# Transformer block with convolution-attention mixer, gated feed-forward and two layer norms

A Trainium2 kernel in raw Bass, and a series of changes to it. Each change is traced through the code, then its result is given.

The kernel runs one transformer block on 1024 rows of width 1024, with a separate instruction stream for each engine and explicit semaphores as the only ordering between engines. Each weight tile is loaded by the sync engine, copied to a float32r high part by the scalar engine and given a low part by gpsimd, and the tensor engine forms each product with these weights from three matmuls per contraction tile: high by high, high by low and low by high. A loop over four key-value heads computes the mixer, after which come an output projection, a first layer norm by channel, and a loop over eleven groups of feed-forward columns. In the last group the tensor engine transposes the residual into PSUM row block by row block and accumulates the down projection on top. The vector, scalar and gpsimd engines then normalise each row block in `raw_b` or `raw_d`, and the sync engine stores it.

## The inputs

The reference program's inputs, by name, type and shape:

~~~text
x: float32 [1, 1024, 1024]
w_in: float32 [1, 1024, 6656]
conv_w: float32 [1, 3, 1024]
attn_sinks: float32 [1, 16]
w_out: float32 [1, 1024, 1024]
ln1_g: float32 [1, 1024]
ln1_b: float32 [1, 1024]
w_gate: float32 [1, 1024, 2816]
w_up: float32 [1, 1024, 2816]
w_down: float32 [1, 2816, 1024]
ln2_g: float32 [1, 1024]
ln2_b: float32 [1, 1024]
~~~

## The kernel

This version passes the check below. Parts that the changes do not touch are left out, as marked.

~~~python
from contextlib import ExitStack
import numpy as np
import concourse.bass as bass
from concourse import mybir
F32 = mybir.dt.float32
F32R = mybir.dt.float32r
ALU = mybir.AluOpType
ACT = mybir.ActivationFunctionType
AX_X = mybir.AxisListType.X
P = 128
D = 1024
S = 1024
DT = D // P
HALF = 512
HD = 64
NQ, NKV = 16, 4
G = NQ // NKV
NB = S // P
DFF = 2816
FT = DFF // P
NG = FT // 2
ALPHA = 2.0 ** 0.25
EPS = 1e-5
NEG = -1e30
SCALE = HD ** -0.5
COL_Q, COL_K, COL_V = 0, D, D + NKV * HD
COL_CB = COL_V + NKV * HD
COL_CC, COL_CH, COL_GC, COL_GA = (COL_CB + D * n for n in (1, 2, 3, 4))
PRO_TILES = 4
TILES = [("q", 0), ("q", 1), ("ga", 0), ("ga", 1)] + [(x, j) for j in (0, 1) for x in ("cc", "ch", "gc", "cb")]
PRO_UNITS = [(0, 0), (1, 0), (0, 1), (1, 1), (2, 0), (2, 1), (3, 0), (3, 1)]
NT = len(TILES)
IN_TILES = PRO_TILES + NKV * NT
OUT_TILES = 2 * DT
COLS = {"q": COL_Q, "ga": COL_GA, "cc": COL_CC, "ch": COL_CH, "cb": COL_CB, "gc": COL_GC}
# ... lines 36 to 48 left out
STEPS = head_schedule()
WARM = [26, 4, 4, 4, 0]
LAST = [("unit", 0), ("rows", 0), ("unit", 1), ("silu", 0), ("rows", 1), ("unit", 2), ("rows", 2), ("unit", 3),
        ("silu", 1)] + [("rows", i) for i in range(3, NB)]
SOFT = 8
def turned(n, kb):
    return 0 if n == 0 else 2 * n - 1 + kb
NTURN = 2 * NB - 1
def build(nc, x, w_in, conv_w, sinks, w_out, ln1_g, ln1_b, w_gate, w_up, w_down, ln2_g, ln2_b, out):
    ctx = ExitStack()
    with ctx:
        def sem(name):
            return ctx.enter_context(nc.semaphore(name))
        def sb(stack, name, shape, dt=F32):
            return stack.enter_context(nc.sbuf_tensor(name, shape, dt))
        def sb_apart(name, first, between):
            whole = sb(ctx, name, [P, 2 * DT * P + P], F32R)
            slot = DT * P + between // 4
            both = whole[:, first // 4:first // 4 + 2 * slot].rearrange("p (s r) -> p s r", s=2)
            return both[:, :, 0:DT * P].rearrange("p s (t c) -> p s t c", c=P)
        act_hi = sb(ctx, "act_hi", [P, DT, S], F32R)
        act_lo = sb(ctx, "act_lo", [P, DT, S], F32R)
        res = sb(ctx, "res", [P, DT, S])
        raw = sb(ctx, "raw", [P, 2, DT, P])
        w_hi = sb_apart("w_hi", 64, 64)
        w_lo = sb_apart("w_lo", 192, 128)
        ident = sb(ctx, "ident", [P, P])
        mean_of = sb(ctx, "mean_of", [P, P])
        cw = sb(ctx, "cw", [P, DT, 3])
        snk = sb(ctx, "snk", [P, NQ])
        lng = sb(ctx, "lng", [P, DT])
        lnb = sb(ctx, "lnb", [P, DT])
        std = sb(ctx, "std", [P, NB // 2])
        inv = sb(ctx, "inv", [P, NB // 2])
        eps = sb(ctx, "eps", [P, 1])
        bn = sb(ctx, "bn", [P, 2, 2, 6])
        mv = sb(ctx, "mv", [P, 2, 2])
        neg_mean = sb(ctx, "neg_mean", [P, 2])
        std2 = sb(ctx, "std2", [P, 2])
        inv2 = sb(ctx, "inv2", [P, 2])
        sb(ctx, "line_up", [P, 120 + 64])
        with ExitStack() as st:
            q_st = sb(st, "q_st", [P, G, S], F32R)
            pt_hi = sb(st, "pt_hi", [P, 2, G * P], F32R)
            pt_lo = sb(st, "pt_lo", [P, 2, G * P], F32R)
            prob = sb(st, "prob", [P, G, 2 * P])
            ks_hi = sb(st, "ks_hi", [P, S], F32R)
            ks_lo = sb(st, "ks_lo", [P, S], F32R)
            vs = sb(st, "vs", [P, NB, 2 * HD], F32R)
            bias = sb(st, "bias", [P, G, 2 * P])
            negdist = sb(st, "negdist", [P, 2 * P])
            mask = sb(st, "mask", [P, 2 * P])
            ccs = sb(st, "ccs", [P, S])
# ... lines 102 to 120 left out
            acc = sb(st, "acc", [P, HALF])
            sq_acc = sb(st, "sq_acc", [P, 2, HALF])
            sq = sb(st, "sq", [P, 2, HALF])
        ln2_rows = sb(late, "ln2_rows", [P, 2, D])
        sb(late, "spare", [P, HALF])
        raw_b = sb(late, "raw_b", [P, 2, DT, P])
        with ExitStack() as st:
            m_hi, m_lo = [], []
            for h in range(2):
                m_hi.append(sb(st, f"m_hi{h}", [P, DT, HALF], F32R))
                m_lo.append(sb(st, f"m_lo{h}", [P, DT, HALF], F32R))
        with ExitStack() as st:
            w_hi_b = sb(st, "w_hi_b", [P, 2, DT, P], F32R)
            w_lo_b = sb(st, "w_lo_b", [P, 2, DT, P], F32R)
            wd_hi = sb(st, "wd_hi", [P, 2, D], F32R)
            wd_lo = sb(st, "wd_lo", [P, 2, D], F32R)
            raw_d = sb(st, "raw_d", [P, 2, D])
            hid_hi = sb(st, "hid_hi", [P, 2, S], F32R)
            hid_lo = sb(st, "hid_lo", [P, 2, S], F32R)
            tanh_g = sb(st, "tanh_g", [P, 2, HALF])
            hid = sb(st, "hid", [P, 2, HALF])
        ps = ctx.enter_context(nc.psum_tensor("ps", [P, 8, HALF], F32))
        SCORE, TURN, OUT = 3, 5, 7
        scores_ps = ps[:, SCORE:SCORE + 2, :].rearrange("p b (g k) -> p (b g) k", k=2 * P)
        x_in = [sem(f"x_in{i}") for i in range(NB)]
        params_in = sem("params_in")
        w_in_s = [sem(f"w_landed{i}") for i in range(2)]
        tables = sem("tables")
# ... lines 149 to 160 left out
        m_hi_s, m_lo_s, xsum_s = sem("m_hi_done"), sem("m_lo_done"), sem("x_sum_done")
        out_s, res_s = sem("out_unit_done"), sem("res_tile_done")
        acc_s, cen_s, sq_s = sem("channel_sum_step"), sem("centred"), sem("squared")
        even_s, odd_s, stat_s = sem("even_squares_step"), sem("odd_squares_step"), sem("stat_done")
        std_s, inv_s, norm_s = sem("std_done"), sem("inverse_done"), sem("normalised")
        n_hi_s, n_lo_s, scaled_s = sem("norm_hi_done"), sem("norm_lo_done"), sem("residual_scaled")
        fw_in = [sem(f"ffn_w_landed{i}") for i in range(6)]
        fw_hi_s, fw_lo_s = sem("ffn_w_hi_done"), sem("ffn_w_lo_done")
        f_s, d_s = sem("gate_up_unit_done"), sem("down_unit_done")
        silu_s, hid_s, add_s = sem("silu_act_step"), sem("hidden_step"), sem("down_added")
        rows_in = sem("ln2_rows_in")
        ot_s, bn_s, std2_s, inv2_s = sem("rows_turned"), sem("row_stats_step"), sem("row_std_done"), sem("row_inverse_done")
        rcen_s, rgam_s, rout_s = sem("rows_centred"), sem("rows_scaled"), sem("rows_done")
        last_s = sem("last_half_row_done")
        stored = [sem(f"stored{i}") for i in range(4)]
        block = ctx.enter_context(nc.Block())
        def half(h):
            return slice(h * HALF, (h + 1) * HALF)
        def blk(n):
            return slice(n * P, (n + 1) * P)
        def fp(ap):
            return ap.bitcast(F32)
        def unit_bank(u):
            return u % 3
        def consumed(k, u):
# ... lines 186 to 196 left out
        def ffn_raw(s):
            return raw_b[:, s] if s < 2 else raw[:, s - 2] if s < 4 else raw_d[:, s - 4]
        def ffn_hi(s):
            return w_hi_b[:, s] if s < 2 else w_hi[:, s - 2] if s < 4 else wd_hi[:, s - 4]
        def ffn_lo(s):
            return w_lo_b[:, s] if s < 2 else w_lo[:, s - 2] if s < 4 else wd_lo[:, s - 4]
        def out_slot(v):
            return 4 + v % 2 if v in (10, 11, 14, 15) else 2 + v % 2
        def out_slot_free(v):
            return v - 1 if v < 10 else DT if v < 12 else v - 3
        def out_hi(v):
            hi = ffn_hi(out_slot(v))
            return hi if v not in (10, 11, 14, 15) else hi.rearrange("p (t c) -> p t c", c=P)
        def out_lo(v):
            lo = ffn_lo(out_slot(v))
            return lo if v not in (10, 11, 14, 15) else lo.rearrange("p (t c) -> p t c", c=P)
        OB = 4
        MEAN, VAR, INV = 6, 7, 5
        ROW_BANKS = [4, 6, 4, 6, 0, 2, 4, 6]
        def row_out(i):
            return raw_b[:, i % 4].rearrange("p t c -> p (t c)") if i % 4 < 2 else raw_d[:, i % 4 - 2]
        def row_banks(i):
            return ps[:, ROW_BANKS[i]:ROW_BANKS[i] + 2, :]
        @block.sync
        def _(sp):
            def load_w(tile_slot, w, col):
                src = w[0, :, bass.ds(col, P)].rearrange("(t p) c -> p t c", p=P)
                sp.dma_start(raw[:, tile_slot], src).then_inc(w_in_s[tile_slot], 16)
            for i in range(NB):
                sp.dma_start(xs[:, i, :], x[0, blk(i), :]).then_inc(x_in[i], 16)
                if i in (0, 3):
                    load_w(i // 3, w_in, COL_V + P * (i // 3))
            with nc.allow_non_contiguous_dma(reason="per-channel parameters, loaded once"):
                sp.dma_start(snk[:], sinks[0:1, :].partition_broadcast(P)).then_inc(params_in, 16)
                for t in range(3):
                    sp.dma_start(cw[:, :, t], conv_w[0, t].rearrange("(m p) -> p m", p=P)).then_inc(params_in, 16)
                for dst, src in ((lng, ln1_g), (lnb, ln1_b)):
                    sp.dma_start(dst[:], src[0].rearrange("(m p) -> p m", p=P)).then_inc(params_in, 16)
            for t in (2, 3):
                sp.wait_ge(w_lo_s, t - 1)
                load_w(t % 2, w_in, COL_K + P * (t - 2))
            with sp.Fori(0, NKV) as k:
                for i, (kind, j) in enumerate(TILES):
                    sp.wait_ge(w_lo_s, k * NT + (PRO_TILES + i - 1))
                    load_w(i % 2, w_in, k * (2 * P) + (COLS[kind] + P * j))
            def load_ffn(g, s):
                if s < 4:
                    w = (w_gate, w_up)[s % 2]
                    src = w[0, :, bass.ds(g * (2 * P) + P * (s // 2), P)].rearrange("(t p) c -> p t c", p=P)
                else:
                    src = w_down[0, bass.ds(g * (2 * P) + P * (s - 4), P), :]
                sp.dma_start(ffn_raw(s), src).then_inc(fw_in[s], 16)
            for v in range(OUT_TILES):
                sp.wait_ge(w_lo_s, IN_TILES + v - 1)
                load_w(v % 2, w_out, P * (v % DT))
                if v == DT:
                    sp.wait_ge(merge_s, 2 * NKV)
                    load_ffn(0, 0)
                    load_ffn(0, 1)
            for s in (2, 3):
                sp.wait_ge(w_lo_s, IN_TILES + OUT_TILES - 3 + s)
                load_ffn(0, s)
            sp.wait_ge(out_s, OUT_TILES)
            load_ffn(0, 4)
            load_ffn(0, 5)
            with sp.Fori(1, NG) as g:
                for s in range(6):
                    sp.wait_ge(fw_lo_s, g * 6 + (s - 5))
                    load_ffn(g, s)
            sp.wait_ge(scaled_s, 2 * DT)
            for n, row in enumerate((ln2_g, ln2_b)):
                sp.dma_start(ln2_rows[:, n, :], row[0:1, :].partition_broadcast(P)).then_inc(rows_in, 16)
            for i in range(NB - 1):
                sp.wait_ge(rout_s, i + 1)
                sp.dma_start(out[0, blk(i), :], row_out(i)).then_inc(stored[i % 4], 16)
            i = NB - 1
            for b, half_done in enumerate((rout_s, last_s)):
                sp.wait_ge(half_done, NB if b == 0 else 1)
                sp.dma_start(out[0, blk(i), half(b)], row_out(i)[:, half(b)]).then_inc(stored[i % 4], 16)
            for i in range(4):
                sp.wait_ge(stored[i], 16 * (NB // 4 + (i == 3)))
        @block.gpsimd
        def _(pool):
            pool.memset(ident[:], 0.0).then_inc(tables, 1)
            pool.wait_ge(tables, 1)
            pool.affine_select(out=ident[:], in_=ident[:], compare_op=ALU.not_equal, fill=1.0, base=0,
                               pattern=[[-1, P]], channel_multiplier=1).then_inc(tables, 1)
            pool.memset(mean_of[:], 1.0 / D).then_inc(tables, 1)
            pool.memset(eps[:], EPS).then_inc(tables, 1)
            pool.memset(u_pad[:, 0:2], 0.0).then_inc(tables, 1)
# ... lines 287 to 295 left out
            for g in range(G):
                pool.memset(slope[:, g:g + 1], float(np.float32(2.0 ** (-8.0 * (g + 1) / NQ)))).then_inc(tables, 1)
            def low_part(count, slot):
                pool.wait_ge(w_hi_s, count)
                pool.tensor_tensor(w_lo[:, slot], raw[:, slot], fp(w_hi[:, slot]), ALU.subtract).then_inc(w_lo_s, 1)
            for t in range(6):
                low_part(t + 1, t % 2)
            def merge(k, h):
                pool.wait_ge(conv_s, k * 24 + (23 + h))
                pool.wait_ge(o_s, k * (3 * NB) + (3 * NB // 2) * (h + 1))
                both = res[:, bass.ds(k * 2, 2), half(h)]
                pool.tensor_tensor(both, both, tga[:, :, half(h)], ALU.add).then_inc(merge_s, 1)
            with pool.Fori(0, NKV) as k:
                for i in range(NT):
# ... lines 310 to 313 left out
            def ffn_low_part(g, s):
                pool.wait_ge(fw_hi_s, g * 6 + (s + 1))
                pool.tensor_tensor(ffn_lo(s), ffn_raw(s), fp(ffn_hi(s)), ALU.subtract).then_inc(fw_lo_s, 1)
            def channel_sum(q, m):
# ... lines 318 to 324 left out
                else:
                    pool.wait_ge(acc_s, 7 * q + m - 1)
                pool.tensor_tensor(acc[:], first, res[:, m, half(q)], ALU.add).then_inc(acc_s, 1)
            def even_squares(q):
                for m in (2, 4, 6):
                    pool.wait_ge(sq_s, 8 * q + m + 1)
                    if m > 2:
                        pool.wait_ge(even_s, 3 * q + m // 2 - 1)
                    pool.tensor_tensor(sq_acc[:, 0], sq_acc[:, 0], sq[:, 0], ALU.add).then_inc(even_s, 1)
            def out_low_part(v):
                pool.wait_ge(w_hi_s, IN_TILES + v + 1)
                pool.tensor_tensor(out_lo(v), raw[:, v % 2], fp(out_hi(v)), ALU.subtract).then_inc(w_lo_s, 1)
# ... lines 337 to 352 left out
            channel_sum(1, 5)
            ffn_low_part(0, 2)
            channel_sum(1, 6)
            channel_sum(1, 7)
            ffn_low_part(0, 3)
            even_squares(1)
            ffn_low_part(0, 4)
            ffn_low_part(0, 5)
            with pool.Fori(1, NG) as g:
                for s in range(6):
                    ffn_low_part(g, s)
            pool.wait_ge(rows_in, 32)
            for i in range(NB):
                cols = slice(0, HALF if i == NB - 1 else D)
                pool.wait_ge(rgam_s, i + 1)
                pool.tensor_tensor(row_out(i)[:, cols], row_out(i)[:, cols], ln2_rows[:, 1, cols],
                                   ALU.add).then_inc(rout_s, 1)
        @block.scalar
        def _(act):
            def high_part(landed, slot, free, count):
                act.wait_ge(w_in_s[slot], landed)
                if free is not None:
                    act.wait_ge(free, count)
                act.activation(w_hi[:, slot], raw[:, slot], ACT.Copy).then_inc(w_hi_s, 1)
            def x_high(i):
                act.wait_ge(x_turned, i + 1)
                st, cg = i // 2, i % 2
                act.activation(act_hi[:, 4 * cg:4 * cg + 4, blk(st)],
                               ps[:, 4 + i % 4, :].rearrange("p (c s) -> p c s", c=4), ACT.Copy).then_inc(x_hi_s, 1)
            for i in range(16):
                x_high(i)
# ... lines 384 to 387 left out
            for n, (t, h) in enumerate(PRO_UNITS):
                act.wait_ge(unit_s, n + 1)
                bank = ps[:, unit_bank(n + 1), :]
                if t < 2:
                    if n >= 2:
                        act.wait_ge(v_turned, n - 1)
                    act.activation(yc[:, half(n % 2)], bank, ACT.Copy).then_inc(v_copied, 1)
                else:
                    j = t - 2
                    for e in range(2):
                        for to in range(2):
                            act.activation(res[to * HD:(to + 1) * HD, 2 * (2 * j + e), half(h)],
                                           bank[e * HD:(e + 1) * HD, :], ACT.Copy).then_inc(k_copied, 1)
                if (t, h) in ((0, 1), (1, 1), (2, 1)):
                    high_part(16 * ((t + 2) // 2 + 1), t % 2, unit_s, n + 1)
            act.wait_ge(v_kept, 8)
            act.wait_ge(k_copied, 16)
            with act.Fori(0, NKV) as k:
                high_part(k * (16 * NT // 2) + 16 * ((PRO_TILES + 1) // 2 + 1), 1, unit_s,
                          k * (2 * NT) + 2 * PRO_TILES)
                act.activation(ks_hi[:], res[:, bass.ds(k * 2, 1), :].rearrange("p a s -> p (a s)"), ACT.Copy).then_inc(prep_act, 1)
                act.activation(vs[:, :, 0:HD],
                               res[:, bass.ds(k * 2 + 1, 1), 0:NB * HD].rearrange("p a (b d) -> p (a b) d", b=NB),
                               ACT.Copy).then_inc(prep_act, 1)
                for step, n in STEPS:
                    if step == "unit":
# ... lines 414 to 417 left out
                        if kind in ("q", "ga", "cc", "gc"):
                            act.wait_ge(unit_s, done)
                        if kind == "q":
                            for e in range(2):
                                rows = slice(e * HD, (e + 1) * HD)
                                act.activation(q_st[rows, 2 * j + e, half(h)], bank[rows, :],
                                               ACT.Copy).then_inc(q_hi_s, 1)
                        elif kind == "ga":
                            act.activation(tga[:, j, half(h)], bank, ACT.Tanh, scale=0.5).then_inc(ga_s, 1)
                        elif kind == "cc":
                            if j:
# ... lines 429 to 455 left out
            def mixer_high(h, m):
                act.activation(m_hi[h][:, m], res[:, m, half(h)], ACT.Copy, scale=0.5).then_inc(m_hi_s, 1)
# ... lines 458 to 464 left out
            def ffn_high_part(g, s, free, count):
                act.wait_ge(fw_in[s], (g + 1) * 16)
                act.wait_ge(free, count)
                act.activation(ffn_hi(s), ffn_raw(s), ACT.Copy).then_inc(fw_hi_s, 1)
            def squares(q, ms=range(DT)):
                for m in ms:
                    act.wait_ge(cen_s, 8 * q + m + 1)
                    if m >= 2 and 3 * q + (m - 2) // 2:
                        act.wait_ge((even_s, odd_s)[m % 2], 3 * q + (m - 2) // 2)
                    dst = sq_acc[:, m] if m < 2 else sq[:, m % 2]
                    act.activation(dst, res[:, m, half(q)], ACT.Square).then_inc(sq_s, 1)
            def root(q):
                act.wait_ge(stat_s, 3 * q + 2)
                act.activation(std[:], ps[:, VAR, 0:4], ACT.Sqrt, bias=eps[:]).then_inc(std_s, 1)
            def norm_high(q, ms):
                for m in ms:
                    act.wait_ge(norm_s, 8 * q + m + 1)
                    act.activation(act_hi[:, m, half(q)], res[:, m, half(q)], ACT.Identity,
                                   bias=lnb[:, m:m + 1]).then_inc(n_hi_s, 1)
            def out_high_part(v):
                act.wait_ge(w_in_s[v % 2], 16 * ((IN_TILES + v) // 2 + 1))
                act.wait_ge(out_s, out_slot_free(v))
                act.activation(out_hi(v), raw[:, v % 2], ACT.Copy).then_inc(w_hi_s, 1)
            act.wait_ge(params_in, 16 * 6)
            out_high_part(2)
# ... lines 490 to 506 left out
            def silu(g, h, t):
                act.wait_ge(f_s, g * 8 + (4 * h + 2 * t + 1))
                if h:
                    act.wait_ge(hid_s, g * 12 + (3 * t + 1))
                act.activation(tanh_g[:, t], ps[:, 2 * t, :], ACT.Tanh, scale=0.5).then_inc(silu_s, 1)
                act.wait_ge(hid_s, g * 12 + (6 * h + 3 * t + 2))
                act.activation(hid_hi[:, t, half(h)], hid[:, t], ACT.Copy, scale=0.5).then_inc(silu_s, 1)
            squares(1)
            silu(0, 0, 0)
# ... lines 516 to 518 left out
            ffn_high_part(0, 4, out_s, OUT_TILES)
            ffn_high_part(0, 5, out_s, OUT_TILES)
            with act.Fori(0, NG - 1) as g:
                silu(g, 1, 0)
                silu(g, 1, 1)
                for s in range(4):
                    ffn_high_part(g + 1, s, f_s, g * 8 + 8)
                for s in (4, 5):
                    ffn_high_part(g + 1, s, d_s, g * 16 + 16)
                act.wait_ge(hid_s, g * 12 + 12)
                silu(g + 1, 0, 0)
                silu(g + 1, 0, 1)
            def row_centre(i):
                act.wait_ge(bn_s, 4 * i + 3)
                act.activation(std2[:, i % 2:i % 2 + 1], mv[:, i % 2, 1:2], ACT.Sqrt, bias=eps[:]).then_inc(std2_s, 1)
                act.wait_ge(bn_s, 4 * i + 4)
                if i >= 4:
                    act.wait_ge(stored[i % 4], 16 * (i // 4))
                for bs in ((0, 2),) if i < NB - 1 else ((0, 1), (1, 2)):
                    cols = slice(bs[0] * HALF, bs[1] * HALF)
                    act.activation(row_out(i)[:, cols].rearrange("p (b s) -> p b s", s=HALF),
                                   row_banks(i)[:, bs[0]:bs[1]], ACT.Identity,
                                   bias=neg_mean[:, i % 2:i % 2 + 1]).then_inc(rcen_s, 1)
            for step, n in LAST:
                if step == "silu":
                    silu(NG - 1, 1, n)
                elif step == "rows":
                    row_centre(n)
        @block.vector
        def _(dve):
            dve.wait_ge(tables, 13)
            for i in range(16):
                dve.wait_ge(x_hi_s, i + 1)
                st, cg = i // 2, i % 2
                dst = (slice(None), slice(4 * cg, 4 * cg + 4), blk(st))
                dve.tensor_tensor(act_lo[dst], ps[:, 4 + i % 4, :].rearrange("p (c s) -> p c s", c=4),
                                  fp(act_hi[dst]), ALU.subtract).then_inc(x_lo_s, 1)
            for i in range(4):
                j, h = PRO_UNITS[i]
                dve.wait_ge(v_turned, i + 1)
# ... lines 559 to 563 left out
            with dve.Fori(0, NKV) as k:
                def prep_done(n):
                    dve.wait_ge(prep_dve, k * 9 + n)
# ... lines 567 to 573 left out
                for g in range(G):
                    dve.scalar_tensor_tensor(out=bias[:, g], in0=negdist[:], scalar=slope[:, g:g + 1], in1=mask[:],
                                             op0=ALU.mult, op1=ALU.add).then_inc(prep_dve, 1)
                prep_done(6)
                dve.tensor_scalar(slope[:], slope[:], 2.0 ** (-8.0 * G / NQ), None, ALU.mult).then_inc(prep_dve, 1)
                dve.tensor_copy(snkc[:], snk[:, bass.ds(k * G, G)]).then_inc(prep_dve, 1)
                dve.tensor_copy(cwc[:], cw[:, bass.ds(k * 2, 2), :]).then_inc(prep_dve, 1)
                prep_done(9)
                def conv_done(j, n):
                    if 12 * j + n:
                        dve.wait_ge(conv_s, k * 24 + (12 * j + n))
                def unit(n):
# ... lines 586 to 590 left out
                    if kind == "q":
                        for e in range(2):
                            rows, other = slice(e * HD, (e + 1) * HD), slice((1 - e) * HD, (2 - e) * HD)
                            dve.wait_ge(q_hi_s, k * 8 + (4 * j + 2 * h + 2))
                            dve.tensor_tensor(q_st[other, 2 * j + e, cols], bank[rows, :],
                                              fp(q_st[rows, 2 * j + e, cols]), ALU.subtract).then_inc(q_lo_s, 1)
                    elif kind == "ch":
                        dve.wait_ge(unit_s, done)
                        dve.wait_ge(cc_s, k * 4 + (2 * j + h + 1))
                        conv_done(j, 4 * h)
                        dve.tensor_tensor(u_pad[:, 2 + h * HALF:2 + (h + 1) * HALF], bank, ccs[:, cols],
                                          ALU.mult).then_inc(conv_s, 1)
                        conv_done(j, 4 * h + 1)
                        dve.tensor_scalar(yc[:, cols], u_pad[:, h * HALF:(h + 1) * HALF], cwc[:, j, 0:1], None,
                                          ALU.mult).then_inc(conv_s, 1)
                        for t in (1, 2):
                            conv_done(j, 4 * h + 1 + t)
# ... lines 608 to 620 left out
                def soft_done(n, step):
                    if SOFT * n + step:
                        dve.wait_ge(soft_s, k * (SOFT * NB) + (SOFT * n + step))
# ... lines 624 to 636 left out
                def normalise(n):
                    lo = P if n == 0 else 0
                    dve.wait_ge(exp_s, k * (5 * NB) + (5 * n + 5))
                    dve.tensor_tensor(rden[:], rsum[:], sink_e[:], ALU.add).then_inc(soft_s, 1)
                    soft_done(n, 6)
                    dve.reciprocal(rden[:], rden[:]).then_inc(soft_s, 1)
                    soft_done(n, 7)
                    dve.tensor_tensor(prob[:, :, lo:], prob[:, :, lo:],
                                      rden[:].rearrange("p (g o) -> p g o", o=1).broadcast_to([P, G, 2 * P - lo]),
                                      ALU.mult).then_inc(soft_s, 1)
                def gate_attention(n):
                    def o_done(i):
                        if 3 * n + i:
                            dve.wait_ge(o_s, k * (3 * NB) + (3 * n + i))
# ... lines 651 to 676 left out
            def mixer_low(h, m):
                dve.wait_ge(m_hi_s, DT * h + m + 1)
                dve.scalar_tensor_tensor(out=m_lo[h][:, m], in0=res[:, m, half(h)], scalar=0.5,
                                         in1=fp(m_hi[h][:, m]), op0=ALU.mult, op1=ALU.subtract).then_inc(m_lo_s, 1)
            def x_sum(h, m):
                dve.wait_ge(m_lo_s, DT * h + m + 1)
                dve.tensor_tensor(res[:, m, half(h)], fp(act_hi[:, m, half(h)]), fp(act_lo[:, m, half(h)]),
                                  ALU.add).then_inc(xsum_s, 1)
            def centre(q):
                def odd_squares(m):
                    dve.wait_ge(sq_s, 8 * q + m + 1)
                    if m > 3:
                        dve.wait_ge(odd_s, 3 * q + m // 2 - 1)
                    dve.tensor_tensor(sq_acc[:, 1], sq_acc[:, 1], sq[:, 1], ALU.add).then_inc(odd_s, 1)
# ... lines 691 to 698 left out
            def invert(q):
                dve.wait_ge(std_s, q + 1)
                dve.reciprocal(inv[:], std[:]).then_inc(inv_s, 1)
            def norm_low(q, m):
                dve.wait_ge(n_hi_s, 8 * q + m + 1)
                dve.scalar_tensor_tensor(out=act_lo[:, m, half(q)], in0=res[:, m, half(q)], scalar=lnb[:, m:m + 1],
                                         in1=fp(act_hi[:, m, half(q)]), op0=ALU.add,
                                         op1=ALU.subtract).then_inc(n_lo_s, 1)
            def normalise_half(q, ms):
                dve.wait_ge(stat_s, 3 * q + 3)
                dve.wait_ge(sq_s, 8 * q + 8)
                for m in ms:
                    tile = res[:, m, half(q)]
                    dve.scalar_tensor_tensor(out=tile, in0=tile, scalar=lng[:, m:m + 1], in1=ps[:, INV, :],
                                             op0=ALU.mult, op1=ALU.mult).then_inc(norm_s, 1)
                    if m > ms[0]:
                        norm_low(q, m - 1)
                norm_low(q, ms[-1])
            def scale_residual(q):
                dve.wait_ge(n_lo_s, 8 * q + 8)
                for m in range(DT):
                    dve.tensor_scalar(res[:, m, half(q)], res[:, m, half(q)], lnb[:, m:m + 1], ALPHA,
                                      ALU.add, ALU.mult).then_inc(scaled_s, 1)
            dve.memset(inv[:], 0.0).then_inc(res_s, OB)
            for m in range(DT):
                mixer_low(0, m)
            for v in range(OUT_TILES):
# ... lines 726 to 730 left out
                dve.scalar_tensor_tensor(out=res[:, m, half(h)], in0=res[:, m, half(h)], scalar=ALPHA,
                                         in1=ps[:, v % OB, :], op0=ALU.mult, op1=ALU.add).then_inc(res_s, 1)
                if h == 0:
                    mixer_low(1, m)
# ... lines 735 to 744 left out
            def hidden(g, h, t):
                dve.wait_ge(silu_s, g * 8 + (4 * h + 2 * t + 1))
                if h:
                    dve.wait_ge(hid_s, g * 12 + (3 * t + 3))
                dve.scalar_tensor_tensor(out=hid[:, t], in0=tanh_g[:, t], scalar=1.0, in1=ps[:, 2 * t, :],
                                         op0=ALU.add, op1=ALU.mult).then_inc(hid_s, 1)
                dve.wait_ge(f_s, g * 8 + (4 * h + 2 * t + 2))
                dve.wait_ge(hid_s, g * 12 + (6 * h + 3 * t + 1))
                dve.tensor_tensor(hid[:, t], hid[:, t], ps[:, 2 * t + 1, :], ALU.mult).then_inc(hid_s, 1)
                dve.wait_ge(silu_s, g * 8 + (4 * h + 2 * t + 2))
                dve.scalar_tensor_tensor(out=hid_lo[:, t, half(h)], in0=hid[:, t], scalar=0.5,
                                         in1=fp(hid_hi[:, t, half(h)]), op0=ALU.mult,
                                         op1=ALU.subtract).then_inc(hid_s, 1)
# ... lines 758 to 765 left out
            def add_down(g, v):
                h, m = v // DT, v % DT
                dve.wait_ge(d_s, g * 16 + (v + 1))
                dve.tensor_tensor(res[:, m, half(h)], res[:, m, half(h)], ps[:, 4 + v % 4, :],
                                  ALU.add).then_inc(add_s, 1)
            with dve.Fori(0, NG - 1) as g:
                hidden(g, 1, 0)
                hidden(g, 1, 1)
                for v in range(2 * DT):
                    add_down(g, v)
                dve.wait_ge(add_s, g * 16 + 16)
                dve.wait_ge(hid_s, g * 12 + 12)
                hidden(g + 1, 0, 0)
                hidden(g + 1, 0, 1)
            def row_stats(i):
                k = i % 2
                for b in range(2):
                    dve.wait_ge(ot_s, 2 * i + b + 1)
                    dve.bn_stats(bn[:, k, b], row_banks(i)[:, b]).then_inc(bn_s, 1)
                dve.wait_ge(bn_s, 4 * i + 2)
                dve.bn_aggr(mv[:, k], bn[:, k].rearrange("p b s -> p (b s)")).then_inc(bn_s, 1)
                dve.wait_ge(bn_s, 4 * i + 3)
                dve.tensor_scalar(neg_mean[:, k:k + 1], mv[:, k, 0:1], -1.0, None, ALU.mult).then_inc(bn_s, 1)
            def row_scale(i):
                k = i % 2
                dve.wait_ge(std2_s, i + 1)
                dve.reciprocal(inv2[:, k:k + 1], std2[:, k:k + 1]).then_inc(inv2_s, 1)
                dve.wait_ge(inv2_s, i + 1)
                for b in range(1 if i < NB - 1 else 2):
                    cols = slice(0, D) if i < NB - 1 else half(b)
                    dve.wait_ge(rcen_s, i + b + 1)
                    dve.scalar_tensor_tensor(out=row_out(i)[:, cols], in0=row_out(i)[:, cols],
                                             scalar=inv2[:, k:k + 1], in1=ln2_rows[:, 0, cols], op0=ALU.mult,
                                             op1=ALU.mult).then_inc(rgam_s, 1)
            dve.wait_ge(rows_in, 32)
            for step, n in LAST:
                if step == "silu":
                    hidden(NG - 1, 1, n)
                elif step == "rows":
                    row_stats(n)
                    row_scale(n)
            last = row_out(NB - 1)[:, half(1)]
            dve.wait_ge(rgam_s, NB + 1)
            dve.tensor_tensor(last, last, ln2_rows[:, 1, half(1)], ALU.add).then_inc(last_s, 1)
        @block.tensor
        def _(pe):
            def product(bank, w_h, w_l, a_hi, a_lo, tiles, ready=None):
                for t in range(tiles):
                    if ready is not None:
                        ready(t)
                    pe.matmul(bank, w_h(t), a_hi(t), start=(t == 0), stop=False)
                    pe.matmul(bank, w_h(t), a_lo(t), start=False, stop=False)
                    last = pe.matmul(bank, w_l(t), a_hi(t), start=False, stop=(t == tiles - 1))
                return last
            def project(slot, h, bank, ready=None):
                return product(ps[:, bank, :], lambda t: w_hi[:, slot, t], lambda t: w_lo[:, slot, t],
                               lambda t: act_hi[:, t, half(h)], lambda t: act_lo[:, t, half(h)], DT, ready)
            pe.wait_ge(tables, 2)
            def warm_up(n):
                for _ in range(n):
                    pe.transpose(ps[:, 3, 0:P], ident[:], ident[:])
            def turn_x(i):
                st, cg = i // 2, i % 2
                pe.wait_ge(x_in[st], 16)
                if i >= 4:
                    pe.wait_ge(x_lo_s, i - 3)
                for c in range(4):
                    last = pe.transpose(ps[:, 4 + i % 4, blk(c)], xs[:, st, blk(4 * cg + c)], ident[:])
                last.then_inc(x_turned, 1)
            def turn_v(i):
                pe.wait_ge(v_copied, i + 1)
                if i >= 2:
                    pe.wait_ge(v_kept, 2 * (i - 1))
                for b in range(4):
                    last = pe.transpose(ps[:, 3 + i % 2, blk(b)], yc[:, (i % 2) * HALF + b * P:(i % 2) * HALF + (b + 1) * P],
                                        ident[:])
                last.then_inc(v_turned, 1)
            def weave(at, ready=None):
                def hook(t):
                    if ready is not None:
                        ready(t)
                    if t in at:
                        at[t]()
                return hook
# ... lines 850 to 918 left out
            def mean(q):
                pe.wait_ge(acc_s, 7 * (q + 1))
                pe.matmul(ps[:, MEAN, :], mean_of[:], acc[:], start=True, stop=True).then_inc(stat_s, 1)
            def variance(q):
                pe.wait_ge(even_s, 3 * (q + 1))
                pe.wait_ge(odd_s, 3 * (q + 1))
                for b in range(4):
                    for part in range(2):
                        last = pe.matmul(ps[:, VAR, b:b + 1], sq_acc[:, part, blk(b)], mean_of[:, 0:1],
                                         start=(part == 0), stop=(part == 1))
                last.then_inc(stat_s, 1)
            def spread(q):
                pe.wait_ge(inv_s, q + 1)
                for b in range(4):
                    last = pe.matmul(ps[:, INV, blk(b)], inv[:, b:b + 1].broadcast_to([P, P]), ident[:],
                                     start=True, stop=True)
                last.then_inc(stat_s, 1)
            def project_out(h, v, w, bank, at={}):
                pe.wait_ge(w_lo_s, v + (IN_TILES + 1))
                pe.wait_ge(res_s, v + 1)
                return product(ps[:, bank, :], lambda t: out_hi(w)[:, t], lambda t: out_lo(w)[:, t],
                               lambda t: m_hi[h][:, t], lambda t: m_lo[h][:, t], DT,
                               weave(at, lambda t: pe.wait_ge(m_lo_s, DT * h + t + 1))).then_inc(out_s, 1)
# ... lines 942 to 947 left out
            def gate_up(g, h, s, ready=None):
                if h == 0:
                    pe.wait_ge(fw_lo_s, g * 6 + (s + 1))
                w_h, w_l = ffn_hi(s), ffn_lo(s)
                product(ps[:, s, :], lambda t: w_h[:, t], lambda t: w_l[:, t],
                        lambda t: act_hi[:, t, half(h)], lambda t: act_lo[:, t, half(h)], DT,
                        ready).then_inc(f_s, 1)
            def down(g, h, m):
                v = h * DT + m
                if m == 0:
                    pe.wait_ge(fw_lo_s, g * 6 + 6)
                    pe.wait_ge(hid_s, g * 12 + 6 * (h + 1))
                if v >= 4:
                    pe.wait_ge(add_s, g * 16 + (v - 3))
                product(ps[:, 4 + v % 4, :], lambda t: wd_hi[:, t, blk(m)], lambda t: wd_lo[:, t, blk(m)],
                        lambda t: hid_hi[:, t, half(h)], lambda t: hid_lo[:, t, half(h)], 2).then_inc(d_s, 1)
# ... lines 964 to 968 left out
            def second_half(g, s):
                pe.wait_ge(hid_s, g * 12 + (3 * (s // 2) + 1 + s % 2))
                gate_up(g, 1, s, (lambda t: pe.wait_ge(n_lo_s, DT + t + 1)) if s == 0 else None)
# ... lines 972 to 975 left out
                    for m in range(DT):
                        down(g, h, m)
                for s in range(4):
                    pe.wait_ge(hid_s, g * 12 + (6 + 3 * (s // 2) + 1 + s % 2))
                    gate_up(g + 1, 0, s)
                pe.wait_ge(add_s, g * 16 + 2 * DT)
            def last_rows(i):
                g = NG - 1
                pe.wait_ge(hid_s, g * 12 + 6 * (i // 4 + 1))
                if i == 0:
                    pe.wait_ge(fw_lo_s, g * 6 + 6)
                if ROW_BANKS[i] in ROW_BANKS[:i]:
                    pe.wait_ge(rcen_s, max(j for j in range(i) if ROW_BANKS[j] == ROW_BANKS[i]) + 1)
                for b in range(2):
                    bank = row_banks(i)[:, b]
                    for c in range(4):
                        pe.matmul(bank[:, blk(c)], res[:, 4 * b + c, blk(i)], ident[:], is_transpose=True,
                                  start=(c == 0), stop=False)
                    for t in range(2):
                        pe.matmul(bank, hid_hi[:, t, blk(i)], wd_hi[:, t, half(b)], start=False, stop=False)
                        pe.matmul(bank, hid_hi[:, t, blk(i)], wd_lo[:, t, half(b)], start=False, stop=False)
                        last = pe.matmul(bank, hid_lo[:, t, blk(i)], wd_hi[:, t, half(b)], start=False, stop=(t == 1))
                    last.then_inc(ot_s, 1)
            for step, n in LAST:
                if step == "unit":
                    second_half(NG - 1, n)
                elif step == "rows":
                    last_rows(n)
_INS = ["x", "w_in", "conv_w", "attn_sinks", "w_out", "ln1_g", "ln1_b", "w_gate", "w_up", "w_down", "ln2_g", "ln2_b"]
def kernel(**inputs):
    import concourse.bacc as bacc
    from concourse.bass_utils import run_bass_kernel_spmd
    nc = bacc.Bacc("TRN2", target_bir_lowering=False, num_devices=1)
    arrays, args = {}, []
    for name in _INS:
        a = np.ascontiguousarray(inputs[name])
        arrays[f"in_{name}"] = a
        args.append(nc.dram_tensor(f"in_{name}", a.shape, mybir.dt.from_np(a.dtype), kind="ExternalInput").ap())
    out = nc.dram_tensor("out", (1, S, D), F32, kind="ExternalOutput").ap()
    build(nc, *args, out)
    r = run_bass_kernel_spmd(nc, [arrays], core_ids=[0])
    return r.results[0]["out"]
~~~

## The check

Each version is built for the chip and then run in the instruction-level simulator with its race detector on. The run must end, and the outputs must be finite and agree with the reference within bounds. A version can fail by a data race (a PSUM bank conflict among them), a semaphore race, a deadlock, NaN or inf, wrong values, a read of memory that it has not written, or a refusal by the build. The simulator fills memory that was never written with NaN and refuses most reads of bytes that still belong to an earlier tile.

## Change 1, to the kernel above

~~~diff
--- before.py
+++ after.py
@@ -61,17 +61,12 @@
             return ctx.enter_context(nc.semaphore(name))
         def sb(stack, name, shape, dt=F32):
             return stack.enter_context(nc.sbuf_tensor(name, shape, dt))
-        def sb_apart(name, first, between):
-            whole = sb(ctx, name, [P, 2 * DT * P + P], F32R)
-            slot = DT * P + between // 4
-            both = whole[:, first // 4:first // 4 + 2 * slot].rearrange("p (s r) -> p s r", s=2)
-            return both[:, :, 0:DT * P].rearrange("p s (t c) -> p s t c", c=P)
         act_hi = sb(ctx, "act_hi", [P, DT, S], F32R)
         act_lo = sb(ctx, "act_lo", [P, DT, S], F32R)
         res = sb(ctx, "res", [P, DT, S])
         raw = sb(ctx, "raw", [P, 2, DT, P])
-        w_hi = sb_apart("w_hi", 64, 64)
-        w_lo = sb_apart("w_lo", 192, 128)
+        w_hi = sb(ctx, "w_hi", [P, 2, DT, P], F32R)
+        w_lo = sb(ctx, "w_lo", [P, 2, DT, P], F32R)
         ident = sb(ctx, "ident", [P, P])
         mean_of = sb(ctx, "mean_of", [P, P])
         cw = sb(ctx, "cw", [P, DT, 3])
@@ -86,7 +81,7 @@
         neg_mean = sb(ctx, "neg_mean", [P, 2])
         std2 = sb(ctx, "std2", [P, 2])
         inv2 = sb(ctx, "inv2", [P, 2])
-        sb(ctx, "line_up", [P, 120 + 64])
+        sb(ctx, "line_up", [P, 120])
         with ExitStack() as st:
             q_st = sb(st, "q_st", [P, G, S], F32R)
             pt_hi = sb(st, "pt_hi", [P, 2, G * P], F32R)
@@ -270,8 +265,8 @@
                 sp.wait_ge(rout_s, i + 1)
                 sp.dma_start(out[0, blk(i), :], row_out(i)).then_inc(stored[i % 4], 16)
             i = NB - 1
-            for b, half_done in enumerate((rout_s, last_s)):
-                sp.wait_ge(half_done, NB if b == 0 else 1)
+            for b in range(2):
+                sp.wait_ge(last_s, b + 1)
                 sp.dma_start(out[0, blk(i), half(b)], row_out(i)[:, half(b)]).then_inc(stored[i % 4], 16)
             for i in range(4):
                 sp.wait_ge(stored[i], 16 * (NB // 4 + (i == 3)))
~~~

The change gives w_hi and w_lo plain two-slot allocations in place of sb_apart, shrinks line_up, and makes both half-row stores of the last row wait on last_s. Two things are to be checked: whether w_hi and w_lo in their new layout hold both slots where every user indexes them, and whether last_s reaches each count the sync engine waits for, after the half that it guards.

Both tensors become `[P, 2, DT, P]`, so a slot holds 1024 elements and slot 1 starts at 1024. The users index `w_hi[:, slot]`, `w_lo[:, slot, t]` and `w_hi[:, s - 2]`, with slot 0 or 1 and t below 8, the same shape that `sb_apart` returned. `line_up` is bound to no name and is only padding. The layout holds every use.

Row 7 sits in `raw_d[:, 1]`, and its halves have different last writers. Pool adds the second row of `ln2_rows` to columns 0 to 511 and raises `rout_s` to 8. The vector engine waits for `rgam_s` at `NB + 1`, adds to columns 512 to 1023 and raises `last_s` to 1; it awaits no `rout_s`. The sync engine has awaited `rout_s` only up to 7, for row 6.

At b = 0, `sp.wait_ge(last_s, b + 1)` therefore orders the store of half 0 after the add to the other half, and not after Pool's eighth add. The DMA reads `raw_d` unordered with that write. A second fault follows: at b = 1 the wait asks for 2 of a semaphore raised once. The unguarded store stands before it.

Verdict: it fails with a data race.

Result: the version failed with a data race.

~~~text
RaceCondition: Single-core race (core 0)
READ(raw_d) without proper synchronization with prior op WRITE(raw_d) which is Pool instruction #188, but this READ is only synchronized with Pool instructions through #187. The current op is SDMA packets on HWDGE queue of SP (qSPDynamicHW) engines 0,1,2,3,4,5,6,7,8,9,10,11,12,13,14,15 (#157 on engine 0).
Prior Instruction I-558 :  PL TensorTensor wait:S[rows_scaled]>=8 out=[dt.float32@raw_d_set+1024:[[2048, 128], [1, 512]]] in=[dt.float32@raw_d_set+1024:[[2048, 128], [1, 512]], dt.float32@ln2_rows_set+1024:[[2048, 128], [1, 512]]] op=AluOpType.add  update:S[rows_done]++1
[cut]
~~~

## Change 2, to the kernel above

~~~diff
--- before.py
+++ after.py
@@ -61,17 +61,12 @@
             return ctx.enter_context(nc.semaphore(name))
         def sb(stack, name, shape, dt=F32):
             return stack.enter_context(nc.sbuf_tensor(name, shape, dt))
-        def sb_apart(name, first, between):
-            whole = sb(ctx, name, [P, 2 * DT * P + P], F32R)
-            slot = DT * P + between // 4
-            both = whole[:, first // 4:first // 4 + 2 * slot].rearrange("p (s r) -> p s r", s=2)
-            return both[:, :, 0:DT * P].rearrange("p s (t c) -> p s t c", c=P)
         act_hi = sb(ctx, "act_hi", [P, DT, S], F32R)
         act_lo = sb(ctx, "act_lo", [P, DT, S], F32R)
         res = sb(ctx, "res", [P, DT, S])
         raw = sb(ctx, "raw", [P, 2, DT, P])
-        w_hi = sb_apart("w_hi", 64, 64)
-        w_lo = sb_apart("w_lo", 192, 128)
+        w_hi = sb(ctx, "w_hi", [P, 2, DT, P], F32R)
+        w_lo = sb(ctx, "w_lo", [P, 2, DT, P], F32R)
         ident = sb(ctx, "ident", [P, P])
         mean_of = sb(ctx, "mean_of", [P, P])
         cw = sb(ctx, "cw", [P, DT, 3])
@@ -86,7 +81,7 @@
         neg_mean = sb(ctx, "neg_mean", [P, 2])
         std2 = sb(ctx, "std2", [P, 2])
         inv2 = sb(ctx, "inv2", [P, 2])
-        sb(ctx, "line_up", [P, 120 + 64])
+        sb(ctx, "line_up", [P, 120])
         with ExitStack() as st:
             q_st = sb(st, "q_st", [P, G, S], F32R)
             pt_hi = sb(st, "pt_hi", [P, 2, G * P], F32R)
@@ -985,7 +980,7 @@
                 if i == 0:
                     pe.wait_ge(fw_lo_s, g * 6 + 6)
                 if ROW_BANKS[i] in ROW_BANKS[:i]:
-                    pe.wait_ge(rcen_s, max(j for j in range(i) if ROW_BANKS[j] == ROW_BANKS[i]) + 1)
+                    pe.wait_ge(rgam_s, max(j for j in range(i) if ROW_BANKS[j] == ROW_BANKS[i]) + 1)
                 for b in range(2):
                     bank = row_banks(i)[:, b]
                     for c in range(4):
~~~

The change gives w_hi and w_lo plain two-slot allocations, shrinks line_up, and makes last_rows wait on rgam_s instead of rcen_s before it reuses a pair of PSUM banks. Two things are to be checked: whether rgam_s at the awaited count implies that every read of those banks is over, and whether the vector engine can reach that count without work the tensor engine has yet to issue.

`ROW_BANKS` is `[4, 6, 4, 6, 0, 2, 4, 6]`, so rows 2, 3, 6 and 7 wait for `rgam_s` at 1, 2, 3 and 4, for earlier rows 0, 1, 2 and 3. Row j's pair has two readers: `bn_stats` on the vector engine and the activation in `row_centre`. `bn_aggr` waits for both statistics, and `row_centre(j)` waits for `bn_s` at 4j + 4, so `rcen_s` at j + 1 follows every read. `row_scale(j)` passes `dve.wait_ge(rcen_s, i + b + 1)`, here j + 1, before it raises `rgam_s` to j + 1. Every read of the reused pair is over.

In `LAST` the vector engine starts with row 0, which needs only `last_rows(0)` from the tensor engine. Row 1 follows `hidden(NG - 1, 1, 0)`, which needs units 0 and 1. The tensor engine issues unit 0, rows 0, unit 1 and rows 1 ahead of rows 2 and 3. Row 2 needs `last_rows(2)`, and row 3 needs units 2 and 3 and `last_rows(3)`, all issued ahead of rows 6 and 7. The `stored` wait in `row_centre` begins at row 4, beyond the rows awaited here. No wait closes a circle.

Verdict: it passes the check.

Result: the version passed the check.

## Change 3, on top of change 2

~~~diff
--- before.py
+++ after.py
@@ -165,7 +165,7 @@
         silu_s, hid_s, add_s = sem("silu_act_step"), sem("hidden_step"), sem("down_added")
         rows_in = sem("ln2_rows_in")
         ot_s, bn_s, std2_s, inv2_s = sem("rows_turned"), sem("row_stats_step"), sem("row_std_done"), sem("row_inverse_done")
-        rcen_s, rgam_s, rout_s = sem("rows_centred"), sem("rows_scaled"), sem("rows_done")
+        rgam_s, rscl_s, rout_s = sem("rows_centred"), sem("rows_scaled"), sem("rows_done")
         last_s = sem("last_half_row_done")
         stored = [sem(f"stored{i}") for i in range(4)]
         block = ctx.enter_context(nc.Block())
@@ -357,11 +357,9 @@
                 for s in range(6):
                     ffn_low_part(g, s)
             pool.wait_ge(rows_in, 32)
-            for i in range(NB):
-                cols = slice(0, HALF if i == NB - 1 else D)
-                pool.wait_ge(rgam_s, i + 1)
-                pool.tensor_tensor(row_out(i)[:, cols], row_out(i)[:, cols], ln2_rows[:, 1, cols],
-                                   ALU.add).then_inc(rout_s, 1)
+            for i in range(NB - 1):
+                pool.wait_ge(rscl_s, i + 1)
+                pool.tensor_tensor(row_out(i), row_out(i), ln2_rows[:, 1, :], ALU.add).then_inc(rout_s, 1)
         @block.scalar
         def _(act):
             def high_part(landed, slot, free, count):
@@ -523,22 +521,24 @@
                 act.wait_ge(hid_s, g * 12 + 12)
                 silu(g + 1, 0, 0)
                 silu(g + 1, 0, 1)
-            def row_centre(i):
+            def row_root(i):
                 act.wait_ge(bn_s, 4 * i + 3)
+                if i >= 2:
+                    act.wait_ge(inv2_s, i - 1)
                 act.activation(std2[:, i % 2:i % 2 + 1], mv[:, i % 2, 1:2], ACT.Sqrt, bias=eps[:]).then_inc(std2_s, 1)
-                act.wait_ge(bn_s, 4 * i + 4)
-                if i >= 4:
-                    act.wait_ge(stored[i % 4], 16 * (i // 4))
-                for bs in ((0, 2),) if i < NB - 1 else ((0, 1), (1, 2)):
-                    cols = slice(bs[0] * HALF, bs[1] * HALF)
-                    act.activation(row_out(i)[:, cols].rearrange("p (b s) -> p b s", s=HALF),
-                                   row_banks(i)[:, bs[0]:bs[1]], ACT.Identity,
-                                   bias=neg_mean[:, i % 2:i % 2 + 1]).then_inc(rcen_s, 1)
+            def row_scale(i):
+                act.wait_ge(inv2_s, i + 1)
+                act.wait_ge(rgam_s, i + 1)
+                act.activation(row_out(i), row_out(i), ACT.Copy, scale=inv2[:, i % 2:i % 2 + 1]).then_inc(rscl_s, 1)
+            def row_act(i):
+                if i:
+                    row_scale(i - 1)
+                row_root(i)
             for step, n in LAST:
                 if step == "silu":
                     silu(NG - 1, 1, n)
                 elif step == "rows":
-                    row_centre(n)
+                    row_act(n)
         @block.vector
         def _(dve):
             dve.wait_ge(tables, 13)
@@ -772,36 +772,54 @@
                 dve.wait_ge(hid_s, g * 12 + 12)
                 hidden(g + 1, 0, 0)
                 hidden(g + 1, 0, 1)
-            def row_stats(i):
+            def row_stats(i, b):
+                dve.wait_ge(ot_s, 2 * i + b + 1)
+                dve.bn_stats(bn[:, i % 2, b], row_banks(i)[:, b]).then_inc(bn_s, 1)
+            def row_mean(i):
                 k = i % 2
-                for b in range(2):
-                    dve.wait_ge(ot_s, 2 * i + b + 1)
-                    dve.bn_stats(bn[:, k, b], row_banks(i)[:, b]).then_inc(bn_s, 1)
                 dve.wait_ge(bn_s, 4 * i + 2)
+                if i >= 2:
+                    dve.wait_ge(std2_s, i - 1)
                 dve.bn_aggr(mv[:, k], bn[:, k].rearrange("p b s -> p (b s)")).then_inc(bn_s, 1)
                 dve.wait_ge(bn_s, 4 * i + 3)
                 dve.tensor_scalar(neg_mean[:, k:k + 1], mv[:, k, 0:1], -1.0, None, ALU.mult).then_inc(bn_s, 1)
-            def row_scale(i):
+            def row_centre(i):
                 k = i % 2
-                dve.wait_ge(std2_s, i + 1)
-                dve.reciprocal(inv2[:, k:k + 1], std2[:, k:k + 1]).then_inc(inv2_s, 1)
-                dve.wait_ge(inv2_s, i + 1)
+                dve.wait_ge(bn_s, 4 * i + 4)
+                if i >= 4:
+                    dve.wait_ge(stored[i % 4], 16 * (i // 4))
                 for b in range(1 if i < NB - 1 else 2):
                     cols = slice(0, D) if i < NB - 1 else half(b)
-                    dve.wait_ge(rcen_s, i + b + 1)
-                    dve.scalar_tensor_tensor(out=row_out(i)[:, cols], in0=row_out(i)[:, cols],
-                                             scalar=inv2[:, k:k + 1], in1=ln2_rows[:, 0, cols], op0=ALU.mult,
-                                             op1=ALU.mult).then_inc(rgam_s, 1)
+                    banks = row_banks(i).rearrange("p b s -> p (b s)")
+                    dve.scalar_tensor_tensor(out=row_out(i)[:, cols], in0=banks[:, cols], scalar=neg_mean[:, k:k + 1],
+                                             in1=ln2_rows[:, 0, cols], op0=ALU.add, op1=ALU.mult).then_inc(rgam_s, 1)
+            def row_inverse(i):
+                dve.wait_ge(std2_s, i + 1)
+                if i >= 2:
+                    dve.wait_ge(rscl_s, i - 1)
+                dve.reciprocal(inv2[:, i % 2:i % 2 + 1], std2[:, i % 2:i % 2 + 1]).then_inc(inv2_s, 1)
+            def rows(i):
+                row_stats(i, 0)
+                if i:
+                    row_inverse(i - 1)
+                    row_centre(i - 1)
+                row_stats(i, 1)
+                row_mean(i)
             dve.wait_ge(rows_in, 32)
             for step, n in LAST:
                 if step == "silu":
                     hidden(NG - 1, 1, n)
                 elif step == "rows":
-                    row_stats(n)
-                    row_scale(n)
-            last = row_out(NB - 1)[:, half(1)]
-            dve.wait_ge(rgam_s, NB + 1)
-            dve.tensor_tensor(last, last, ln2_rows[:, 1, half(1)], ALU.add).then_inc(last_s, 1)
+                    rows(n)
+            n = NB - 1
+            row_centre(n)
+            row_inverse(n)
+            dve.wait_ge(inv2_s, NB)
+            for b, done in enumerate((rout_s, last_s)):
+                cols = half(b)
+                dve.wait_ge(rgam_s, NB + b)
+                dve.scalar_tensor_tensor(out=row_out(n)[:, cols], in0=row_out(n)[:, cols], scalar=inv2[:, n % 2:n % 2 + 1],
+                                         in1=ln2_rows[:, 1, cols], op0=ALU.mult, op1=ALU.add).then_inc(done, 1)
         @block.tensor
         def _(pe):
             def product(bank, w_h, w_l, a_hi, a_lo, tiles, ready=None):
~~~

The change centres rows on the vector engine, scales them on the scalar engine one row behind, and finishes the last row on the vector engine. Two things are to be checked: whether each rout_s count the sync engine awaits identifies finished rows when gpsimd and vector both raise it, and whether mv, std2, inv2 and neg_mean slots are rewritten only after their last readers.

Pool's loop is `for i in range(NB - 1)`, so Pool raises `rout_s` seven times, once for each of rows 0 to 6. The vector engine raises it once, through `done`, for half 0 of row 7. The sync engine awaits i + 1 for row i, then `NB`. Ahead of the vector engine's step, `row_centre(7)` waits for `stored[3]` at 16, so the sync engine has passed its wait for 4. `row_inverse(7)` waits for `rscl_s` at 6, which counts scaling by the scalar engine and not Pool's adds. Neither orders the step after the sync engine's wait for 5. With Pool at 4, the vector engine's increment makes 5, and row 4 leaves `raw_b[:, 0]` without Pool's add. The count does not identify a finished row.

The statistics slots hold. `row_mean(i)` awaits `std2_s` at i - 1, `row_root(i)` awaits `inv2_s` at i - 1, and `row_inverse(i)` awaits `rscl_s` at i - 1. For `neg_mean`, `row_inverse(i - 1)` awaits `row_root(i - 1)`, queued behind `row_scale(i - 2)`, which awaited `row_centre(i - 2)`; the Trainium skill's page on PSUM calls that queue strict FIFO.

Verdict: it fails with a semaphore race.

Result: the version failed with a semaphore race.

~~~text
SemaphoreRace: DVE (I-2435) increments semaphore 177:rows_done from 7 to 8 and is not ordered after SP (I-278)'s wait for it >= 5, which can be met by Pool (I-552) (incremented it to 5) and also by this update: on hardware the wait may pass after either.
~~~

## Change 4, on top of change 2

~~~diff
--- before.py
+++ after.py
@@ -61,12 +61,18 @@
             return ctx.enter_context(nc.semaphore(name))
         def sb(stack, name, shape, dt=F32):
             return stack.enter_context(nc.sbuf_tensor(name, shape, dt))
+        def sb_apart(stack, name, first, between):
+            room = -(-(2 * DT * P + (first + 2 * between) // 4) // P) * P
+            whole = sb(stack, name, [P, room], F32R)
+            slot = DT * P + between // 4
+            both = whole[:, first // 4:first // 4 + 2 * slot]
+            return both.rearrange("p (s r) -> p s r", s=2)[:, :, 0:DT * P].rearrange("p s (t c) -> p s t c", c=P)
         act_hi = sb(ctx, "act_hi", [P, DT, S], F32R)
         act_lo = sb(ctx, "act_lo", [P, DT, S], F32R)
         res = sb(ctx, "res", [P, DT, S])
         raw = sb(ctx, "raw", [P, 2, DT, P])
-        w_hi = sb(ctx, "w_hi", [P, 2, DT, P], F32R)
-        w_lo = sb(ctx, "w_lo", [P, 2, DT, P], F32R)
+        w_hi = sb_apart(ctx, "w_hi", 64, 64)
+        w_lo = sb_apart(ctx, "w_lo", 64, 64)
         ident = sb(ctx, "ident", [P, P])
         mean_of = sb(ctx, "mean_of", [P, P])
         cw = sb(ctx, "cw", [P, DT, 3])
@@ -125,10 +131,10 @@
                 m_hi.append(sb(st, f"m_hi{h}", [P, DT, HALF], F32R))
                 m_lo.append(sb(st, f"m_lo{h}", [P, DT, HALF], F32R))
         with ExitStack() as st:
-            w_hi_b = sb(st, "w_hi_b", [P, 2, DT, P], F32R)
-            w_lo_b = sb(st, "w_lo_b", [P, 2, DT, P], F32R)
-            wd_hi = sb(st, "wd_hi", [P, 2, D], F32R)
-            wd_lo = sb(st, "wd_lo", [P, 2, D], F32R)
+            w_hi_b = sb_apart(st, "w_hi_b", 256, 448)
+            w_lo_b = sb_apart(st, "w_lo_b", 256, 448)
+            wd_hi = sb_apart(st, "wd_hi", 16, 0).rearrange("p s t c -> p s (t c)")
+            wd_lo = sb_apart(st, "wd_lo", 16, 0).rearrange("p s t c -> p s (t c)")
             raw_d = sb(st, "raw_d", [P, 2, D])
             hid_hi = sb(st, "hid_hi", [P, 2, S], F32R)
             hid_lo = sb(st, "hid_lo", [P, 2, S], F32R)
@@ -980,7 +986,7 @@
                 if i == 0:
                     pe.wait_ge(fw_lo_s, g * 6 + 6)
                 if ROW_BANKS[i] in ROW_BANKS[:i]:
-                    pe.wait_ge(rgam_s, max(j for j in range(i) if ROW_BANKS[j] == ROW_BANKS[i]) + 1)
+                    pe.wait_ge(rcen_s, max(j for j in range(i) if ROW_BANKS[j] == ROW_BANKS[i]) + 1)
                 for b in range(2):
                     bank = row_banks(i)[:, b]
                     for c in range(4):
@@ -1000,7 +1006,7 @@
 def kernel(**inputs):
     import concourse.bacc as bacc
     from concourse.bass_utils import run_bass_kernel_spmd
-    nc = bacc.Bacc("TRN2", target_bir_lowering=False, num_devices=1)
+    nc = bacc.Bacc("TRN2", target_bir_lowering=False, num_devices=1, dynamic_dma_scratch_size=8192)
     arrays, args = {}, []
     for name in _INS:
         a = np.ascontiguousarray(inputs[name])
~~~

The change allocates six weight buffers through sb_apart, returns last_rows to rcen_s, and sets dynamic_dma_scratch_size to 8192. Two things are to be checked: whether the larger buffers fit in SBUF with that scratch size, and whether wd_hi and wd_lo, as out_hi and out_lo use them from v = 10, share no bytes with m_hi[1] or m_lo[1].

`room` is 2176 for `w_hi`, `w_lo`, `wd_hi` and `wd_lo`, 512 bytes more each than 2048 elements, and 2432 for `w_hi_b` and `w_lo_b`, 1536 bytes more each: 5120 bytes per partition in all. The Trainium skill's page on SBUF counts 16 KiB of DMA-descriptor scratch; taken as the size of that scratch in bytes, 8192 frees 8192 bytes. The version it starts from fits, and so does this.

The mixer and feed-forward stacks open on one base, above `raw_b`. There `m_hi[0]` starts at byte 0, `m_lo[0]` at 16384 and `m_hi[1]` at 32768. On the other side `wd_hi` starts at 19456 and `wd_lo` at 28160. With 16 bytes in front, slot 1 of `wd_lo` spans 32272 to 36368, so its last 3600 bytes lie on `m_hi[1]`, all of `m_hi[1][:, 0]` included.

`out_slot(11)` is 5, so `out_lo(11)` is that slot. The scalar engine's high part waits for `out_s` at `DT`, 8, and Pool's subtract for `w_hi_s` at 64. Pool's write is thus ordered after the eight units of half 0 only, while unit 10 of half 1 reads `m_hi[1][:, 0]`. Later units would multiply weight remainders.

Verdict: it fails with a data race.

Result: the version failed with a data race.

~~~text
RaceCondition: Single-core race (core 0)
WRITE(wd_lo) without proper synchronization with prior op READ(m_hi1) which is PE instruction #3472, but this WRITE is only synchronized with PE instructions through #3422.
Prior Instruction I-3975 :  PE Matmult wait:S[m_lo_done]>=9 out=[dt.float32@ps_set+1024:[[4096, 128], [1, 512]]] in=[dt.float32r@m_hi1_set:[[4096, 128], [1, 512]], dt.float32r@wd_hi_set+4:[[2176, 128], [1, 128]]] start_tensor_calc=True stop_tensor_calc=False tile_size=(128, 128) tile_position=(0, 0) 
Current Instruction I-451 :  PL TensorTensor wait:S[w_hi_done]>=64 out=[dt.float32r@wd_lo_set+1028:[[2176, 128], [1, 1024]]] in=[dt.float32@raw_set+1024:[[2048, 128], [1, 1024]], dt.float32@wd_hi_set+1028:[[2176, 128], [1, 1024]]] op=AluOpType.subtract  update:S[w_lo_done]++1
~~~

## Change 5, on top of change 2

~~~diff
--- before.py
+++ after.py
@@ -61,12 +61,18 @@
             return ctx.enter_context(nc.semaphore(name))
         def sb(stack, name, shape, dt=F32):
             return stack.enter_context(nc.sbuf_tensor(name, shape, dt))
+        def sb_apart(stack, name, first, between):
+            room = -(-(2 * DT * P + (first + 2 * between) // 4) // P) * P
+            whole = sb(stack, name, [P, room], F32R)
+            slot = DT * P + between // 4
+            both = whole[:, first // 4:first // 4 + 2 * slot]
+            return both.rearrange("p (s r) -> p s r", s=2)[:, :, 0:DT * P].rearrange("p s (t c) -> p s t c", c=P)
         act_hi = sb(ctx, "act_hi", [P, DT, S], F32R)
         act_lo = sb(ctx, "act_lo", [P, DT, S], F32R)
         res = sb(ctx, "res", [P, DT, S])
         raw = sb(ctx, "raw", [P, 2, DT, P])
-        w_hi = sb(ctx, "w_hi", [P, 2, DT, P], F32R)
-        w_lo = sb(ctx, "w_lo", [P, 2, DT, P], F32R)
+        w_hi = sb_apart(ctx, "w_hi", 64, 64)
+        w_lo = sb_apart(ctx, "w_lo", 64, 64)
         ident = sb(ctx, "ident", [P, P])
         mean_of = sb(ctx, "mean_of", [P, P])
         cw = sb(ctx, "cw", [P, DT, 3])
@@ -980,7 +986,7 @@
                 if i == 0:
                     pe.wait_ge(fw_lo_s, g * 6 + 6)
                 if ROW_BANKS[i] in ROW_BANKS[:i]:
-                    pe.wait_ge(rgam_s, max(j for j in range(i) if ROW_BANKS[j] == ROW_BANKS[i]) + 1)
+                    pe.wait_ge(rcen_s, max(j for j in range(i) if ROW_BANKS[j] == ROW_BANKS[i]) + 1)
                 for b in range(2):
                     bank = row_banks(i)[:, b]
                     for c in range(4):
~~~

The change allocates w_hi and w_lo through an sb_apart that pads and spaces their two slots, and makes last_rows wait on rcen_s instead of rgam_s. Two things are to be checked: whether both slots lie inside the padded tensor without overlap and the total still fits in SBUF, and whether rcen_s at the awaited count implies that every read of the reused banks is over.

For `w_hi` and `w_lo` the call gives first = 64 and between = 64. `room` is 2048 + 48 = 2096 rounded up to a multiple of 128, which is 2176, and `slot` is 1040. `both` spans elements 16 to 2096. Slot 0 holds 16 to 1040 and slot 1 holds 1056 to 2080, 16 elements apart and inside 2176. The last rearrange gives t = 8, c = 128, as `w_hi[:, slot, t]` expects. The kernel printed above builds with `2 * DT * P + P`, also 2176, for each and 184 elements of `line_up`; here `line_up` has 120 and every other allocation is equal, so the total is 256 bytes lower per partition and fits.

Rows 2, 3, 6 and 7 reuse the pairs of rows 0, 1, 2 and 3 and await `rcen_s` at 1, 2, 3 and 4. `row_centre` raises it once for each of those rows, when the activation that reads both banks completes. That activation waits for `bn_s` at 4i + 4, and `bn_aggr` had waited for 4i + 2, so both `bn_stats` reads are finished too. After that `row_scale` reads `row_out(i)` in SBUF. The banks are free at the awaited count.

Verdict: it passes the check.

Result: the version passed the check.
